# A change to a kernel

A Trainium2 kernel in raw Bass. Each change is traced through the code before it is run; then its result is given, and at the end why.

## The inputs

From the reference program:

~~~python
D_MODEL = 1024
BATCH = 1
SEQ = 1024
DEPTH = 1
HEAD_DIM = 64
N_Q_HEADS = 8
N_KV_HEADS = 2
Q_PER_KV = N_Q_HEADS // N_KV_HEADS
ATTN_WIDTH = N_Q_HEADS * HEAD_DIM
KV_WIDTH = N_KV_HEADS * HEAD_DIM
WINDOW = 128
BLOCK = 128
ROPE_THETA = 500000.0
ROT_DIM = HEAD_DIM // 4
POOL_WINDOWS = (2, 4, 8, 16)
N_POOL_GROUPS = len(POOL_WINDOWS)
POOL_WIDTH = D_MODEL - ATTN_WIDTH
POOL_GROUP_WIDTH = POOL_WIDTH // N_POOL_GROUPS
MIX_WIDTH = ATTN_WIDTH + POOL_WIDTH
IN_PROJ_WIDTH = ATTN_WIDTH + 2 * KV_WIDTH + POOL_WIDTH
D_FF = 2816
FFN_RESIDUAL_WEIGHT = 0.5
LN_EPS = 1e-5
DEEPNORM_ALPHA = (2.0 * DEPTH) ** 0.25
DEEPNORM_BETA = (8.0 * DEPTH) ** -0.25
N_SUBLAYERS = 3
ADA_WIDTH = 3 * N_SUBLAYERS * D_MODEL
NEG_INF = -1e30
kernel_name = "hymba_swa_sink_multiscale_pool_macaron_deepnorm_adaln"
_drawn_inputs = setup_inputs
def setup_inputs(seed: int = 0) -> dict:
    key = jax.random.key(seed)
    ks = jax.random.split(key, 24)
    L, D = DEPTH, D_MODEL
    def nrm(k, shape, scale):
        return jax.random.normal(k, shape, jnp.float32) * scale
    v_cols = jnp.ones((IN_PROJ_WIDTH,), jnp.float32).at[
        ATTN_WIDTH + KV_WIDTH:ATTN_WIDTH + 2 * KV_WIDTH].set(DEEPNORM_BETA)
    return {
        "x": nrm(ks[0], (BATCH, SEQ, D), 1.0),
        "c": nrm(ks[1], (BATCH, D), 1.0),
        "w_ada": nrm(ks[2], (L, D, ADA_WIDTH), 0.1 * D ** -0.5),
        "b_ada": nrm(ks[3], (L, ADA_WIDTH), 0.01),
        "ffn1_w1": nrm(ks[4], (L, D, D_FF), D ** -0.5),
        "ffn1_w3": nrm(ks[5], (L, D, D_FF), D ** -0.5),
        "ffn1_w2": nrm(ks[6], (L, D_FF, D), DEEPNORM_BETA * D_FF ** -0.5),
        "ln1_g": 1.0 + nrm(ks[7], (L, D), 0.05),
        "ln1_b": nrm(ks[8], (L, D), 0.05),
        "w_in": nrm(ks[9], (L, D, IN_PROJ_WIDTH), D ** -0.5) * v_cols,
        "b_in": nrm(ks[10], (L, IN_PROJ_WIDTH), 0.01),
        "attn_sinks": nrm(ks[11], (L, N_Q_HEADS), 0.5),
        "w_pool": nrm(ks[12], (L, N_POOL_GROUPS, POOL_GROUP_WIDTH, POOL_GROUP_WIDTH), POOL_GROUP_WIDTH ** -0.5),
        "pool_scale": 1.0 + nrm(ks[13], (L, POOL_WIDTH), 0.1),
        "w_out": nrm(ks[14], (L, MIX_WIDTH, D), DEEPNORM_BETA * MIX_WIDTH ** -0.5),
        "b_out": nrm(ks[15], (L, D), 0.01),
        "ln2_g": 1.0 + nrm(ks[16], (L, D), 0.05),
        "ln2_b": nrm(ks[17], (L, D), 0.05),
        "ffn2_w1": nrm(ks[18], (L, D, D_FF), D ** -0.5),
        "ffn2_w3": nrm(ks[19], (L, D, D_FF), D ** -0.5),
        "ffn2_w2": nrm(ks[20], (L, D_FF, D), DEEPNORM_BETA * D_FF ** -0.5),
        "ln3_g": 1.0 + nrm(ks[21], (L, D), 0.05),
        "ln3_b": nrm(ks[22], (L, D), 0.05),
    }
def setup_inputs(seed=0):
    import zlib
    import numpy as np
    out = dict(_drawn_inputs(seed))
    spreads = {}
    factors = {'b_ada': 8.0, 'b_in': 21.408, 'attn_sinks': 30.059, 'b_out': 7.036}
    for name, (base, spread) in spreads.items():
        noise = np.random.default_rng([zlib.crc32(name.encode()), seed]).standard_normal(out[name].shape)
        drawn = base * np.exp(spread * noise) if base else spread * noise
        out[name] = __import__('jax').numpy.asarray(drawn.astype(out[name].dtype))
    for name, factor in factors.items():
        out[name] = (out[name] * factor).astype(out[name].dtype)
    return out
~~~

## The kernel

This version passes the check below. Parts that the changes do not touch are left out, as marked.

~~~python
import concourse.bass as bass
from concourse import mybir
from contextlib import ExitStack
P = 128
D = 1024
S = 1024
H = 512
KC = D // P
FF = 2816
ITER = FF // (2 * P)
HEAD = 64
NH = 8
WIN = (2, 4, 8, 16)
PAD = 16
ALPHA = 2.0 ** 0.25
EPS = 1e-5
# ... lines 17 to 21 left out
MIX0 = 2 * ITER
ADA_EARLY = 2
ADA_UNITS = NVEC - ADA_EARLY
V_BADA, V_LN, V_BOUT, V_BIN, V_PS = 0, 72, 120, 128, 138
NV = 142
C_A, C_B, C_AG, C_AB, C_GATE, C_N = 0, 8, 16, 24, 32, 40
# ... lines 28 to 32 left out
NZ = 10
OUT0 = 2 * NZ
OUT_DMAS = 3
def pair_dmas(n):
    if n < MIX0 or n >= PAIR0[1]:
        return 2
    m = 2 * (n - MIX0)
    if m < OUT0:
        return sum(Z_DMAS[Z_ORDER[m // NZ][m % NZ + j][0]] for j in range(2))
# ... lines 42 to 47 stand in the diff
def layer(nc, t, o_out):
    f32, f32r, u32 = mybir.dt.float32, mybir.dt.float32r, mybir.dt.uint32
    ALU, ACT, AX = mybir.AluOpType, mybir.ActivationFunctionType, mybir.AxisListType
# ... lines 51 to 60 left out
    u_hi = at("u_hi", [P, KC, S], f32r)
    u_lo = at("u_lo", [P, KC, S], f32r)
    acc = at("acc", [P, KC, S], f32)
    w_raw = [at(f"w_raw{s}", [P, 2, KC, P], f32) for s in range(2)]
    w_hi = [at(f"w_hi{s}", [P, 2, KC, P], f32r) for s in range(2)]
    w_lo = [at(f"w_lo{s}", [P, 2, KC, P], f32r) for s in range(2)]
    hid = at("hid", [P, 4, PAD + H], f32)
    scratch = at("scratch", [P, 3, D], f32)
    ident = at("ident", [P, P], f32)
    ones = at("ones", [P, P], f32)
    mean_w = at("mean_w", [P, P], f32)
    vec = at("vec", [P, NV], f32)
    mods = at("mods", [P, NVEC * KC], f32)
    coef = at("coef", [P, 4 * C_N], f32)
# ... lines 75 to 77 left out
    var_eps = small[:, 4:8]
# ... lines 79 to 110 left out
    with ctx:
        ps = ctx.enter_context(nc.psum_tensor("ps", [P, 8, H], f32))
        def sem(name):
            return ctx.enter_context(nc.semaphore(name))
# ... lines 115 to 125 left out
        ab_done, silu_ok, g_ok, gh_ok, gl_ok = (sem(n) for n in ("ab_done", "silu_ok", "g_ok", "gh_ok", "gl_ok"))
        f_done, f_used = sem("f_done"), sem("f_used")
        ada_tile = [sem("ada_tile0"), sem("ada_tile1")]
        ada_acc, ada_red = sem("ada_acc"), sem("ada_red")
        ln_sum, ln_mean, ln_cent, ln_sq, sq_used = (sem(n) for n in ("ln_sum", "ln_mean", "ln_cent", "ln_sq", "sq_used"))
        ln_var, ln_veps, ln_rstd, ln_diag, ln_bc, ln_t = (sem(n) for n in ("ln_var", "ln_veps", "ln_rstd", "ln_diag", "ln_bc", "ln_t"))
        u32_ok, uh_ok, ul_ok, acc_ok = (sem(n) for n in ("u32_ok", "uh_ok", "ul_ok", "acc_ok"))
        z_done, z_used, o_used = sem("z_done"), sem("z_used"), sem("o_used")
        sink_in, tab_in, rope_in, mask_ok, sink_ok = sem("sink_in"), sem("tab_in"), sem("rope_in"), sem("mask_ok"), sem("sink_ok")
        shuf_ok, rope_s, rope_c, rope_ok = sem("shuf_ok"), sem("rope_s"), sem("rope_c"), sem("rope_ok")
        v_t, v_ok = sem("v_t"), sem("v_ok")
        pad_ok, win_ok, diff_ok, carry_ok = sem("pad_ok"), sem("win_ok"), sem("diff_ok"), sem("carry_ok")
        pool_done, ph_ok, pl_ok = sem("pool_done"), sem("ph_ok"), sem("pl_ok")
# ... lines 139 to 145 stand in the diff
        def new_input(st, c):
            if st == 0:
                return acc[:, c, tok(1)]
            return x_u32[:, c % 2] if st == 1 else scratch[:, 1 + c % 2, 0:H]
# ... lines 150 to 152 left out
        def load_ffn_pair(sp, f, i, j):
            for a, w in enumerate((w1[f], w3[f])):
                src = w.rearrange("(k p) n -> p k n", p=P)[:, :, bass.ds(i * (2 * P) + j * P, P)]
                sp.dma_start(w_raw[j][:, a], src).then_inc(raw_in[j], 16)
        def load_w2(sp, f, i):
            src = w2[f].rearrange("(m j p) n -> m p j n", p=P, j=2)[bass.ds(i, 1)]
            sp.dma_start(w2_raw[:, :, :], src.rearrange("m p j n -> (m p) j n")).then_inc(w2_in, 16)
        def load_mix_pair(sp, n):
            for j in range(2):
                m = 2 * (n - MIX0) + j
                dst = w_raw[n % 2][:, j]
                if m < OUT0:
                    kind, c = Z_ORDER[m // NZ][m % NZ]
                    src = t["w_in"].rearrange("(k p) n -> p k n", p=P)
# ... lines 167 to 173 left out
                else:
                    col = (m - OUT0) % KC * P
                    wo = t["w_out"][:, col:col + P]
                    for a in range(2):
                        src = wo[a * 4 * HEAD:(a + 1) * 4 * HEAD].rearrange("(c d) n -> d c n", d=HEAD)
# ... lines 179 to 183 left out
        def _(sp):
# ... lines 185 to 210 left out
            for n in range(MIX0 + 2, PAIR0[1]):
                sp.wait_ge(wl_ok, n - 1)
                load_mix_pair(sp, n)
            for j in range(2):
                sp.wait_ge(wl_ok, PAIR0[1] + j - 1)
                load_ffn_pair(sp, 1, 0, j)
            sp.wait_ge(yl_ok, 16)
            sp.wait_ge(pl_ok, 8)
            load_w2(sp, 1, 0)
            with sp.Fori(0, ITER - 1) as i:
# ... lines 221 to 227 stand in the diff
                sp.wait_ge(stored[s], 16 * (2 * KC // 4))
        @block.gpsimd
        def _(pool):
            pool.memset(ident[:, :], 0.0).then_inc(small_ok, 1)
            pool.memset(ones[:, :], 1.0).then_inc(small_ok, 1)
            pool.memset(mean_w[:, :], 1.0 / D).then_inc(small_ok, 1)
# ... lines 234 to 271 left out
        def split_product(pe, out, w_h, w_l, x_h, x_l, start, stop):
            pe.matmul(out, w_h, x_h, start=start, stop=False)
            pe.matmul(out, w_h, x_l, start=False, stop=False)
# ... lines 275 to 295 stand in the diff
                    pe.wait_ge(w2l_ok, 2 * (ITER * f + i) + 2)
                for d in range(d0, d1):
                    above(pe, f_used, 2 * KC * (ITER * f + i) + KC * h + d - 1)
                    out = ps[:, 4 + d % 2]
                    for j in range(2):
                        mm = split_product(pe, out, w2_hi[:, j, d * P:(d + 1) * P], w2_lo[:, j, d * P:(d + 1) * P],
                                           g_hi[:, h, j], g_lo[:, h, j], j == 0, j == 1)
                    mm.then_inc(f_done, 1)
            def ada_reduce(i):
                pe.wait_ge(ada_acc, KC * i + KC)
                for c in range(KC):
# ... lines 307 to 313 stand in the diff
                for b in range(4):
                    mm = pe.matmul(ps[:, 7, b:b + 1], scratch[:, 0, H + b * P:H + (b + 1) * P], mean_w[:, 0:1], start=True, stop=True)
                mm.then_inc(ln_var, 1)
            def spread(s):
                pe.wait_ge(ln_diag, s + 1)
                pe.matmul(ps[:, 7], ones[:, :], scratch[:, 1, 0:H], start=True, stop=True).then_inc(ln_bc, 1)
            pe.wait_ge(const_ok, 1)
            pe.wait_ge(c_in, 16)
            pe.transpose(ps[:, 3, 0:KC], c_rows[:, :], ident[0:KC, 0:KC]).then_inc(c_tr, 1)
# ... lines 323 to 325 left out
            def x_transpose(r):
                h, c = r // KC, r % KC
                above(pe, ul_ok, r - 3)
                for b in range(4):
                    mm = pe.transpose(ps[:, 4 + r % 4, b * P:(b + 1) * P], x_nat[:, 4 * h + b, c * P:(c + 1) * P], ident[:, :])
                mm.then_inc(x_tr, 1)
            for v in (1, 0):
                pe.wait_ge(early_acc[v], KC)
                for c in range(KC):
                    mm = pe.matmul(ps[:, 3, v * KC + c:v * KC + c + 1], acc[:, v, c * P:(c + 1) * P], ones[:, 0:1], start=True, stop=True)
            mm.then_inc(mod0_ps, 1)
# ... lines 337 to 340 left out
            def ffn(f):
                if f == 0:
                    def more_x(r0, r1):
# ... lines 344 to 350 stand in the diff
                    up(0, 0, 1, 1)
                    ada_reduce(0)
# ... lines 353 to 362 stand in the diff
                def steady(i, ada):
                    up(f, i, 0, 0)
                    up(f, i, 1, 0)
                    down(f, i - 1, 1)
                    up(f, i, 0, 1)
# ... lines 368 to 374 left out
                with pe.Fori(ADA_UNITS if f == 0 else 1, ITER - 1) as i:
                    steady(i, False)
                i, s = ITER - 1, 4 * f
# ... lines 378 to 403 stand in the diff
                    mm = pe.transpose(ps[:, 4 + 2 * h, b * P:(b + 1) * P], v_tr[:, b * P:(b + 1) * P], ident[:, :])
                mm.then_inc(v_t, 1)
            def scores(n):
# ... lines 407 to 411 left out
                for c in range(4):
                    out = ps[:, 2 + c // 2, c % 2 * 2 * P:(c % 2 + 1) * 2 * P]
                    k0, out = (0, out[:, P:]) if b == 0 else ((b - 1) * P, out)
                    mm = pe.matmul(out, q_sb[rows, c, q0:q0 + P], k_sb[rows, k0:(b + 1) * P], start=True, stop=True)
                mm.then_inc(sc_done, 1)
            def transposes(n):
                pe.wait_ge(prob_ok, n + 1)
                for c in range(4):
                    mm = pe.transpose(ps[:, 4, c * P:(c + 1) * P], probs[:, c], ident[:, :])
                mm.then_inc(t_done, 1)
            def values(n):
# ... lines 423 to 426 left out
                mm = pe.matmul(ps[:, 5], v_sb[:, b], pt[:, 0], start=True, stop=(b == 0))
                if b > 0:
                    mm = pe.matmul(ps[:, 5], v_sb[:, b - 1], pt[:, 1], start=False, stop=True)
                mm.then_inc(pv_done, 1)
            def pool_mix(r):
                pe.wait_ge(diff_ok, r + 1)
                pe.wait_ge(tab_in, 32)
# ... lines 434 to 456 stand in the diff
                    v_transposes(1)
                if 1 <= s <= 8:
# ... lines 459 to 471 left out
                if s >= 1:
                    values(7 + s)
# ... lines 474 to 498 stand in the diff
        @block.scalar
        def _(act):
            def w_split(n, slot, landed, used):
                if used is not None:
                    act.wait_ge(*used)
                act.wait_ge(raw_in[slot], landed)
                act.activation(w_hi[slot][:, :, :, :], w_raw[slot][:, :, :, :], ACT.Copy).then_inc(wh_ok, 1)
            def w2_split(f, i):
                above(act, f_done, 2 * KC * (ITER * f + i))
                act.wait_ge(w2_in, 16 * (ITER * f + i + 1))
                for j in range(2):
                    act.activation(w2_hi[:, j], w2_raw[:, j], ACT.Copy).then_inc(w2h_ok, 1)
            def silu(f, i, j, h):
                e = 4 * (ITER * f + i) + 2 * h + j
                act.wait_ge(ab_done, 2 * e + 1)
                act.activation(hid[:, j, 0:H], ps[:, 2 * j], ACT.Silu).then_inc(silu_ok, 1)
            def gate_hi(f, i, j, h):
                e = 4 * (ITER * f + i) + 2 * h + j
# ... lines 517 to 543 stand in the diff
                    (1, 4, t["b_in"][:, 512:IN_W], 6), (1, 10, t["pool_scale"], 4)]
            for r, row, src, n in rows:
                act.dma_start(vec_rows[r][row:row + n, :], src.rearrange("a (n p) -> (a n) p", p=P)).then_inc(vec_in, 16)
            for a in range(2):
                src = t["b_in"][:, a * 256:(a + 1) * 256].rearrange("a (c d) -> (a c) d", d=HEAD)
                act.dma_start(vec_rows[1][0:4, a * HEAD:(a + 1) * HEAD], src).then_inc(vec_in, 16)
# ... lines 550 to 553 left out
            def ffn(f):
                st, s = 4 * f, 4 * f - 1
                last = ITER - 1
                if f == 0:
# ... lines 558 to 560 left out
                    for c in range(KC):
                        input_hi(1, c)
                        if c == 3:
                            silu(0, 0, 0, 0)
# ... lines 565 to 579 stand in the diff
                        gate_hi(f, i, j, 1)
                        w_split(None, j, raw_count(PAIR0[f] + j) + 32 * (i + 1),
                                (ab_done, 8 * (ITER * f + i) + 6 + 2 * j))
# ... lines 583 to 589 left out
                with act.Fori(1, last) as i:
                    steady(i)
                for j in range(2):
# ... lines 593 to 603 stand in the diff
                    w_split(MIX0 + 1, 1, raw_count(MIX0 + 1), (ab_done, 8 * last + 8))
            ffn(0)
            def next_pair(m):
                n = MIX0 + m // 2 + 2
                w_split(n, n % 2, raw_count(n), (z_done, m + 1))
            def drain(m):
                h = m // NZ
                kind, c = Z_ORDER[h][m % NZ]
                act.wait_ge(z_done, m + 1)
# ... lines 613 to 644 left out
            def attn_hi(n):
                b, rows = n // 2, slice(n % 2 * HEAD, (n % 2 + 1) * HEAD)
                act.wait_ge(pv_done, n + 1)
                act.activation(u_hi[rows, 0:4, b * P:(b + 1) * P], ps[rows, 5].rearrange("p (c q) -> p c q", c=4), ACT.Copy).then_inc(yh_ok, 1)
            def pool_hi(r):
                h, g = r // 4, r % 4
                act.wait_ge(pool_done, r + 1)
                act.activation(u_hi[:, 4 + g, tok(h)], ps[:, 7], ACT.Copy, scale=vec[:, V_PS + g:V_PS + g + 1]).then_inc(ph_ok, 1)
            for c in range(KC):
                input_hi(2, c)
# ... lines 655 to 660 stand in the diff
            next_pair(3)
            v_store(0)
# ... lines 663 to 669 left out
                    drain(7)
                    next_pair(7)
# ... lines 672 to 677 stand in the diff
                    exps(s)
                drain(NZ + s)
# ... lines 680 to 697 left out
            squares(2)
            next_pair(OUT0 + KC + 1)
            next_pair(OUT0 + KC + 3)
            for c in range(KC):
# ... lines 702 to 714 stand in the diff
            def w_low(slot, n):
                dve.wait_ge(wh_ok, n + 1)
                dve.tensor_tensor(w_lo[slot][:, :, :, :], w_raw[slot][:, :, :, :], w_hi[slot][:, :, :, :].bitcast(f),
                                  ALU.subtract).then_inc(wl_ok, 1)
            def w2_low(f_, i):
                for j in range(2):
                    dve.wait_ge(w2h_ok, 2 * (ITER * f_ + i) + j + 1)
                    dve.tensor_tensor(w2_lo[:, j], w2_raw[:, j], w2_hi[:, j].bitcast(f), ALU.subtract).then_inc(w2l_ok, 1)
            def gated(f_, i, j, h):
                e = 4 * (ITER * f_ + i) + 2 * h + j
                dve.wait_ge(silu_ok, e + 1)
                dve.wait_ge(ab_done, 2 * e + 2)
                above(dve, gl_ok, e - 1)
# ... lines 728 to 734 stand in the diff
                    dve.wait_ge(f_done, q + 1)
# ... lines 736 to 741 stand in the diff
                    above(dve, ada_red, i)
                    dve.tensor_scalar(scratch[:, 2], scratch[:, k % 2], c_act[:, k:k + 1], None, ALU.mult).then_inc(ada_acc, 1)
                else:
                    dve.wait_ge(ada_acc, KC * i + k)
                    dve.scalar_tensor_tensor(scratch[:, 2], scratch[:, k % 2], c_act[:, k:k + 1], scratch[:, 2],
                                             ALU.mult, ALU.add).then_inc(ada_acc, 1)
# ... lines 748 to 756 left out
            def coefs(st):
                cf = C_N * st
# ... lines 759 to 768 left out
                if st == 1:
                    bias = vec[:, V_BOUT:V_BOUT + KC]
                    coef_op(dve.tensor_tensor, small[:, 56:64], gate, bias, ALU.mult)
                    coef_op(dve.tensor_tensor, ab, ab, small[:, 56:64], ALU.add)
                else:
                    coef_op(dve.tensor_scalar, gate, gate, 0.5, None, ALU.mult)
# ... lines 775 to 830 stand in the diff
                    dve.wait_ge(ada_in[v * KC + k], 16)
                    if k == 0:
                        dve.tensor_scalar(acc[:, v], ada_sb[v][:, k], c_act[:, k:k + 1], None, ALU.mult).then_inc(early_acc[v], 1)
                    else:
                        dve.wait_ge(early_acc[v], k)
                        dve.scalar_tensor_tensor(acc[:, v], ada_sb[v][:, k], c_act[:, k:k + 1], acc[:, v],
                                                 ALU.mult, ALU.add).then_inc(early_acc[v], 1)
            dve.wait_ge(vec_t, 2)
            dve.tensor_copy(vec[:, :], ps[:, 2, 0:NV]).then_inc(vec_ok, 1)
# ... lines 840 to 847 left out
            def ffn(f_):
                last = ITER - 1
                if f_ == 0:
# ... lines 851 to 868 left out
                    ada_store(0)
                    dve.wait_ge(mod_ok, 2)
# ... lines 871 to 885 stand in the diff
                    if ada:
                        for k in range(6, KC):
                            ada_step(i, k)
                    gated(f_, i, 1, 1)
# ... lines 890 to 917 left out
                with dve.Fori(ADA_UNITS if f_ == 0 else 1, last) as i:
                    steady(i, False)
                s = 4 * f_
                gated(f_, last, 0, 0)
# ... lines 922 to 958 stand in the diff
                dve.wait_ge(rope_in, 32 * (h + 1))
                tmp = hid[:, r % 2, 0:H]
                above(dve, rope_ok, r - 1)
# ... lines 962 to 965 left out
                dve.tensor_tensor(tmp, tmp, rope[:, 1], ALU.mult).then_inc(rope_s, 1)
                dve.tensor_tensor(x, x, rope[:, 0], ALU.mult).then_inc(rope_c, 1)
# ... lines 968 to 976 left out
            def windows(r):
# ... lines 978 to 981 left out
                n, src = 1, x
# ... lines 983 to 1011 left out
            def softmax(n):
                kv = n % 2
                own = ps[:, 2:4].rearrange("p b (c k) -> p (b c) k", c=2)[:, :, P:2 * P]
# ... lines 1015 to 1035 left out
            def masked_t(n):
                dve.wait_ge(t_done, n + 1)
                above(dve, pv_done, n)
                for a in range(2):
                    dve.tensor_tensor(pt[:, a], ps[:, 4].rearrange("p (c q) -> p c q", c=4),
                                      own_t[:, a].unsqueeze(1).broadcast_to([P, 4, P]), ALU.mult).then_inc(pt_ok, 1)
            def attn_low(n):
                b, rows = n // 2, slice(n % 2 * HEAD, (n % 2 + 1) * HEAD)
                dve.wait_ge(yh_ok, n + 1)
                dve.tensor_tensor(u_lo[rows, 0:4, b * P:(b + 1) * P], ps[rows, 5].rearrange("p (c q) -> p c q", c=4),
                                  u_hi[rows, 0:4, b * P:(b + 1) * P].bitcast(f), ALU.subtract).then_inc(yl_ok, 1)
# ... lines 1047 to 1054 stand in the diff
            dve.wait_ge(f_used, 2 * KC * ITER)
            total(1)
            dve.memset(pool_in[:, :, 0:PAD], 0.0).then_inc(pad_ok, 1)
# ... lines 1058 to 1095 left out
            for s in range(9):
# ... lines 1097 to 1105 left out
                if s < 7 and s % 2 == 0:
                    next_pair(OUT0 + 1 + s)
                if s >= 5:
                    pool_low(s - 1)
                    if s < 8:
# ... lines 1111 to 1120 stand in the diff
            deviation(2)
            diagonal(2)
            out_residual(OUT0 + KC + 3)
            next_pair(OUT0 + KC + 3)
            input_chunks(4, 0, 3)
            out_residual(OUT0 + KC + 4)
            input_chunks(4, 3, 6)
            out_residual(OUT0 + KC + 5)
            next_pair(OUT0 + KC + 5)
            input_chunks(4, 6, KC)
# ... lines 1131 to 1144 stand in the diff
    import numpy as np
    rot = HEAD // 4
# ... lines 1147 to 1171 left out
~~~

## The check

Each version is built for the chip and then run in the instruction-level simulator with its race detector on. The run must end, and the outputs must be finite and agree with the reference within bounds. A version can fail by a data race, a semaphore race, a deadlock, NaN or inf, wrong values, a read of memory that it has not written, or a refusal by the build. The simulator fills memory that was never written with NaN and refuses most reads of bytes that still belong to an earlier tile. The race detector takes semaphore waits and drains, with what follows from them, as order. Queue order serves between TensorE's matmuls and transposes, except in the row-tile case below; on another engine it does not order a compute instruction's write after an earlier compute instruction's read, whatever the distance. It also counts as data races, when nothing orders them, two engines on one PSUM bank and 32-partition quadrant, reads included; two matmuls from different row tiles of one tiling mode into one bank and quadrant; and two Pool instructions in which different Q7 cores both read or both write the same 16 partitions, the cores being counted from each operand's start partition. A wait on an engine's compute instruction covers its earlier compute instructions. Most reads of SBUF or PSUM bytes last written under another tensor's name are refused, padding included.

## Change 1, to the kernel above

~~~diff
--- before.py
+++ after.py
@@ -42,6 +42,8 @@
     return 2 * OUT_DMAS
 def raw_count(n):
     return 16 * sum(pair_dmas(x) for x in range(n % 2, n + 1, 2))
+def sum_count(s):
+    return (KC - 1) * (s + 1) if s < 1 else (KC - 1) * s + 1
 def above(eng, sem, n):
     if not isinstance(n, int) or n > 0:
         eng.wait_ge(sem, n)
@@ -139,7 +141,8 @@
         sc_done, prev_ok, sel_ok, max_ok, neg_ok, sd_ok = (sem(n) for n in ("sc_done", "prev_ok", "sel_ok", "max_ok", "neg_ok", "sd_ok"))
         exp_ok, den_ok, rec_ok, prob_ok = sem("exp_ok"), sem("den_ok"), sem("rec_ok"), sem("prob_ok")
         t_done, pt_ok, pv_done, yh_ok, yl_ok = (sem(n) for n in ("t_done", "pt_ok", "pv_done", "yh_ok", "yl_ok"))
-        fin_ok, fin_t, fin_sb = sem("fin_ok"), sem("fin_t"), sem("fin_sb")
+        fin_ok, fin_t = sem("fin_ok"), sem("fin_t")
+        fin_sb = [sem("fin_sb0"), sem("fin_sb1")]
         stored = [sem(f"stored{i}") for i in range(4)]
         def tok(h):
             return slice(h * H, (h + 1) * H)
@@ -221,7 +224,7 @@
                 prefetch(1, i)
             for r in range(2 * KC):
                 h, c = r // KC, r % KC
-                sp.wait_ge(fin_sb, r + 1)
+                sp.wait_ge(fin_sb[r % 2], r // 2 + 1)
                 dst = o_out[h * H:(h + 1) * H, c * P:(c + 1) * P].rearrange("(b p) n -> p b n", p=P)
                 sp.dma_start(dst, w_raw[0][:, r % 4 // 2, 4 * (r % 2):4 * (r % 2) + 4]).then_inc(stored[r % 4], 16)
             for s in range(4):
@@ -275,21 +278,34 @@
             return pe.matmul(out, w_l, x_h, start=False, stop=stop)
         @block.tensor
         def _(pe):
-            def chunk_product(out, slot, a, h, stage=None):
+            def chunk_product(out, slot, a, h, inside=None):
                 for k in range(KC):
-                    if stage is not None:
-                        pe.wait_ge(ul_ok, KC * stage + k + 1)
                     mm = split_product(pe, out, w_hi[slot][:, a, k], w_lo[slot][:, a, k],
                                        u_hi[:, k, tok(h)], u_lo[:, k, tok(h)], k == 0, k == KC - 1)
+                    if inside and k in inside:
+                        inside[k]()
                 return mm
-            def up(f, i, j, h, stage=None, between=None):
+            def staged_product(out, slot, h, stage, done, inside=None):
+                for k in range(KC):
+                    pe.wait_ge(ul_ok, KC * stage + k + 1)
+                    for a in range(2):
+                        mm = split_product(pe, ps[:, out + a], w_hi[slot][:, a, k], w_lo[slot][:, a, k],
+                                           u_hi[:, k, tok(h)], u_lo[:, k, tok(h)], k == 0, k == KC - 1)
+                        if k == KC - 1:
+                            mm.then_inc(done, 1)
+                    if inside and k in inside:
+                        inside[k]()
+            def up(f, i, j, h, stage=None, between=None, inside=None):
                 e = 4 * (ITER * f + i) + 2 * h + j
                 pe.wait_ge(wl_ok, PAIR0[f] + 2 * i + j + 1)
                 above(pe, g_ok, e - 1)
-                chunk_product(ps[:, 2 * j], j, 0, h, stage).then_inc(ab_done, 1)
+                if stage is not None:
+                    staged_product(2 * j, j, h, stage, ab_done, inside)
+                    return
+                chunk_product(ps[:, 2 * j], j, 0, h).then_inc(ab_done, 1)
                 if between:
                     between()
-                chunk_product(ps[:, 2 * j + 1], j, 1, h).then_inc(ab_done, 1)
+                chunk_product(ps[:, 2 * j + 1], j, 1, h, inside).then_inc(ab_done, 1)
             def down(f, i, h, d0=0, d1=KC):
                 if d0 == 0:
                     pe.wait_ge(gl_ok, 4 * (ITER * f + i) + 2 * h + 2)
@@ -307,7 +323,7 @@
                     mm = pe.matmul(ps[:, 6, c:c + 1], scratch[:, 2, c * P:(c + 1) * P], ones[:, 0:1], start=True, stop=True)
                 mm.then_inc(ada_red, 1)
             def mean(s):
-                pe.wait_ge(ln_sum, s + 1)
+                pe.wait_ge(ln_sum, sum_count(s))
                 pe.matmul(ps[:, 6], mean_w[:, :], scratch[:, 0, 0:H], start=True, stop=True).then_inc(ln_mean, 1)
             def variance(s):
                 pe.wait_ge(sq_used, KC * (s + 1))
@@ -344,7 +360,8 @@
                         pe.wait_ge(x_in1, 16)
                         for r in range(r0, r1):
                             x_transpose(r)
-                    up(0, 0, 0, 0, stage=0, between=lambda: more_x(KC, KC + 4))
+                    up(0, 0, 0, 0, stage=0)
+                    more_x(KC, KC + 4)
                     up(0, 0, 1, 0, between=lambda: more_x(KC + 4, KC + 6))
                     more_x(KC + 6, 2 * KC)
                     up(0, 0, 0, 1, stage=1)
@@ -353,10 +370,8 @@
                     down(0, 0, 0)
                 else:
                     pe.wait_ge(o_used, 2 * KC)
-                    up(1, 0, 0, 0, stage=4)
-                    mean(3)
-                    up(1, 0, 1, 0, between=lambda: variance(3))
-                    spread(3)
+                    up(1, 0, 0, 0, stage=4, inside={0: lambda: mean(3)})
+                    up(1, 0, 1, 0, between=lambda: variance(3), inside={4: lambda: spread(3)})
                     down(1, 0, 0)
                     up(1, 0, 0, 1, stage=5)
                     up(1, 0, 1, 1)
@@ -378,26 +393,41 @@
                 up(f, i, 0, 0)
                 up(f, i, 1, 0)
                 down(f, i - 1, 1)
-                up(f, i, 0, 1)
-                down(f, i, 0)
-                up(f, i, 1, 1, between=lambda: mean(s))
+                up(f, i, 0, 1, between=lambda: down(f, i, 0), inside={2: lambda: mean(s)})
+                up(f, i, 1, 1)
+                variance(s)
                 down(f, i, 1, 0, 2)
-                variance(s)
-                down(f, i, 1, 2, 5)
                 spread(s)
-                down(f, i, 1, 5, KC)
+                if f == 0:
+                    down(f, i, 1, 2, KC)
+                else:
+                    down(f, i, 1, 2, 5)
+                    pe.wait_ge(g_ok, 8 * ITER)
+                    for d in range(5, KC):
+                        down(f, i, 1, d, d + 1)
+                        finish(d - 5)
+            def finish(r):
+                h, c = r // KC, r % KC
+                pe.wait_ge(fin_ok, r + 1)
+                above(pe, fin_sb[r % 2], r // 2)
+                for b in range(4):
+                    mm = pe.transpose(ps[:, r % 2, b * P:(b + 1) * P], acc[:, c, h * H + b * P:h * H + (b + 1) * P], ident[:, :])
+                mm.then_inc(fin_t, 1)
             ffn(0)
-            def project(m, stage=None):
+            def project(m, stage=None, inside=None):
                 if m < 2:
                     pe.wait_ge(g_ok, 4 * ITER)
                 elif m - 2 < OUT0:
-                    pe.wait_ge(z_used, m - 1)
+                    pe.wait_ge(z_used, m - 1 + (stage is not None))
                 else:
                     pe.wait_ge(o_used, m - 1 - OUT0)
                 if m % 2 == 0:
                     pe.wait_ge(wl_ok, MIX0 + m // 2 + 1)
                 h = m // NZ if m < OUT0 else (m - OUT0) // KC
-                chunk_product(ps[:, m % 2], m // 2 % 2, m % 2, h, stage).then_inc(z_done, 1)
+                if stage is not None:
+                    staged_product(0, m // 2 % 2, h, stage, z_done)
+                else:
+                    chunk_product(ps[:, m % 2], m // 2 % 2, m % 2, h, inside).then_inc(z_done, 1)
             def v_transposes(h):
                 pe.wait_ge(z_used, NZ * h + 2)
                 for b in range(4):
@@ -434,23 +464,25 @@
                 above(pe, pl_ok, r)
                 pe.matmul(ps[:, 7], w_pool[:, r % 4], hid[:, 2 + r % 2, PAD:], start=True, stop=True).then_inc(pool_done, 1)
             project(0, stage=2)
-            project(1)
-            mean(1)
-            for m in range(2, 5):
-                project(m)
-                if m == 3:
-                    v_transposes(0)
+            project(2, inside={3: lambda: mean(1)})
+            project(3)
+            v_transposes(0)
+            project(4)
+            project(5)
             variance(1)
-            project(5)
+            project(6)
             spread(1)
-            for m in range(6, NZ):
+            for m in range(7, NZ):
                 project(m)
             for s in range(NZ):
                 if 1 <= s <= 8:
                     transposes(s - 1)
                 if s < 8:
                     scores(s)
-                project(NZ + s, stage=3 if s == 0 else None)
+                if s == 0:
+                    project(NZ, stage=3)
+                elif s > 1:
+                    project(NZ + s)
                 if s < 4:
                     pool_mix(s)
                 if s == 3:
@@ -474,25 +506,22 @@
             pe.wait_ge(yl_ok, 16)
             pe.wait_ge(pl_ok, 8)
             for m in range(KC):
-                project(OUT0 + KC + m)
-                if m == 0:
-                    mean(2)
+                project(OUT0 + KC + m, inside={0: lambda: mean(2)} if m == 0 else None)
                 if m == 2:
                     variance(2)
                 if m == 3:
                     spread(2)
             ffn(1)
-            def finish(r):
-                h, c = r // KC, r % KC
-                pe.wait_ge(fin_ok, r + 1)
-                above(pe, fin_sb, r - 1)
+            finish(3)
+            mean(5)
+            for r in range(4, KC):
+                finish(r)
+            for c in range(KC):
+                pe.wait_ge(ln_sq, KC * 5 + c + 1)
                 for b in range(4):
-                    mm = pe.transpose(ps[:, r % 2, b * P:(b + 1) * P], acc[:, c, h * H + b * P:h * H + (b + 1) * P], ident[:, :])
-                mm.then_inc(fin_t, 1)
-            for r in range(KC):
-                finish(r)
-            mean(5)
-            variance(5)
+                    mm = pe.matmul(ps[:, 2 + b, 0:1], scratch[:, 1 + c % 2, H + b * P:H + (b + 1) * P], mean_w[:, 0:1],
+                                   start=(c == 0), stop=(c == KC - 1))
+                mm.then_inc(sq_used, 1)
             spread(5)
             for r in range(KC, 2 * KC):
                 finish(r)
@@ -517,27 +546,41 @@
                 act.wait_ge(g_ok, e + 1)
                 above(act, f_done, 2 * KC * (ITER * f + i - 1) + KC * h + KC)
                 act.activation(g_hi[:, h, j], hid[:, 2 + j, 0:H], ACT.Copy).then_inc(gh_ok, 1)
-            def squares(s):
+            def squares(s, c0=0, c1=KC):
                 h = s % 2
-                for c in range(KC):
+                for c in range(c0, c1):
                     act.wait_ge(ln_cent, KC * s + c + 1)
                     if c >= 2:
                         act.wait_ge(sq_used, KC * s + c - 1)
                     act.activation(scratch[:, 1 + c % 2, H:], acc[:, c, tok(h)], ACT.Square).then_inc(ln_sq, 1)
             def input_hi(st, c):
                 h, n, cf = st % 2, KC * st + c, C_N * (st // 2)
-                act.wait_ge(u32_ok, n + 1)
                 if st < 2:
+                    act.wait_ge(u32_ok, n + 1)
                     act.activation(acc[:, c, tok(h)], ps[:, 4 + (KC * h + c) % 4], ACT.Copy, scale=ALPHA).then_inc(acc_ok, 1)
-                else:
+                    act.activation(u_hi[:, c, tok(h)], new_input(st, c), ACT.Copy).then_inc(uh_ok, 1)
+                    return
+                a, b = (coef[:, cf + x + c:cf + x + c + 1] for x in (C_A, C_B))
+                act.wait_ge(ln_t, n - 2 * KC + 1)
+                act.wait_ge(ul_ok, n - 1)
+                act.activation(new_input(st, c), acc[:, c, tok(h)], ACT.Identity, bias=b, scale=a).then_inc(u32_ok, 1)
+                act.activation(u_hi[:, c, tok(h)], acc[:, c, tok(h)], ACT.Identity, bias=b, scale=a).then_inc(uh_ok, 1)
+            def keep(st, c0=0, c1=KC):
+                h, cf = st % 2, C_N * (st // 2)
+                for c in range(c0, c1):
+                    act.wait_ge(uh_ok, KC * st + c + 1)
                     act.activation(acc[:, c, tok(h)], acc[:, c, tok(h)], ACT.Identity, bias=coef[:, cf + C_AB + c:cf + C_AB + c + 1],
                                    scale=coef[:, cf + C_AG + c:cf + C_AG + c + 1]).then_inc(acc_ok, 1)
-                act.activation(u_hi[:, c, tok(h)], new_input(st, c), ACT.Copy).then_inc(uh_ok, 1)
+            def affine(h, c):
+                s = 4 + h
+                g, b = (vec[:, V_LN + (4 + v) * KC + c:V_LN + (4 + v) * KC + c + 1] for v in range(2))
+                act.wait_ge(ln_t, KC * s + c + 1)
+                act.activation(acc[:, c, tok(h)], acc[:, c, tok(h)], ACT.Identity, bias=b, scale=g).then_inc(fin_ok, 1)
             def finish(r):
                 act.wait_ge(fin_t, r + 1)
                 above(act, stored[r % 4], 16 * (r // 4))
                 act.activation(w_raw[0][:, r % 4 // 2, 4 * (r % 2):4 * (r % 2) + 4], ps[:, r % 2].rearrange("p (b n) -> p b n", b=4),
-                               ACT.Copy).then_inc(fin_sb, 1)
+                               ACT.Copy).then_inc(fin_sb[r % 2], 1)
             act.dma_start(c_rows[:, :], t["c"].rearrange("a (n p) -> (a n) p", p=P)).then_inc(c_in, 16)
             rows = [(0, 0, t["b_ada"], 72), (0, 72, t["ln1_g"], 8), (0, 80, t["ln1_b"], 8), (0, 88, t["ln2_g"], 8),
                     (0, 96, t["ln2_b"], 8), (0, 104, t["ln3_g"], 8), (0, 112, t["ln3_b"], 8), (0, 120, t["b_out"], 8),
@@ -565,15 +608,17 @@
                             gate_hi(0, 0, 0, 0)
                     w2_split(0, 0)
                 else:
+                    squares(3, 0, 4)
                     silu(1, 0, 0, 0)
                     gate_hi(1, 0, 0, 0)
                     w2_split(1, 0)
-                    squares(3)
+                    squares(3, 4, KC)
                 silu(f, 0, 1, 0)
                 gate_hi(f, 0, 1, 0)
                 if f == 1:
                     for c in range(KC):
                         input_hi(5, c)
+                    keep(5)
                 def half1(i):
                     for j in range(2):
                         silu(f, i, j, 1)
@@ -593,11 +638,12 @@
                     silu(f, last, j, 0)
                     gate_hi(f, last, j, 0)
                 w2_split(f, last)
+                squares(4 * f, 0, 4)
                 silu(f, last, 0, 1)
                 gate_hi(f, last, 0, 1)
                 if f == 0:
                     w_split(MIX0, 0, raw_count(MIX0), (ab_done, 8 * last + 6))
-                squares(4 * f)
+                squares(4 * f, 4, KC)
                 silu(f, last, 1, 1)
                 gate_hi(f, last, 1, 1)
                 if f == 0:
@@ -655,6 +701,7 @@
             drain(0)
             drain(1)
             next_pair(1)
+            keep(2)
             squares(1)
             drain(2)
             drain(3)
@@ -672,6 +719,7 @@
             drain(8)
             drain(9)
             next_pair(9)
+            keep(3)
             for s in range(NZ):
                 if s < 8:
                     before_scores(s)
@@ -702,13 +750,25 @@
                 input_hi(4, c)
                 if c == 3:
                     next_pair(OUT0 + KC + 5)
+            keep(4)
             next_pair(OUT0 + KC + 7)
             ffn(1)
-            for r in range(KC):
-                finish(r)
-            squares(5)
-            for r in range(KC, 2 * KC):
-                finish(r)
+            for c in range(KC):
+                affine(0, c)
+                if c in (2, 4):
+                    finish(c - 2)
+            finish(4)
+            for c in range(KC):
+                act.wait_ge(ln_cent, KC * 5 + c + 1)
+                act.wait_ge(sq_used, KC * 5 + c - 1)
+                act.activation(scratch[:, 1 + c % 2, H:], acc[:, c, tok(1)], ACT.Square).then_inc(ln_sq, 1)
+                if c == 1:
+                    finish(6)
+            affine(1, 0)
+            for c in range(1, KC):
+                affine(1, c)
+                if c % 2 == 1:
+                    finish(KC + c - 1)
         @block.vector
         def _(dve):
             f = f32
@@ -728,7 +788,16 @@
                 dve.tensor_tensor(hid[:, 2 + j, 0:H], hid[:, j, 0:H], ps[:, 2 * j + 1], ALU.mult).then_inc(g_ok, 1)
                 dve.wait_ge(gh_ok, e + 1)
                 dve.tensor_tensor(g_lo[:, h, j], hid[:, 2 + j, 0:H], g_hi[:, h, j].bitcast(f), ALU.subtract).then_inc(gl_ok, 1)
-            def residual(f_, i, h, d0=0, d1=KC):
+            def add_total(s, d, used):
+                if d == 0:
+                    return
+                dve.wait_ge(*used)
+                own = sum_count(s - 1) if s else 0
+                first = scratch[:, 0, 0:H] if d > 1 else acc[:, 0, tok(s % 2)]
+                above(dve, ln_mean, s)
+                above(dve, ln_sum, own + d - 1)
+                dve.tensor_tensor(scratch[:, 0, 0:H], first, acc[:, d, tok(s % 2)], ALU.add).then_inc(ln_sum, 1)
+            def residual(f_, i, h, d0=0, d1=KC, s=None):
                 cf = C_N * (0 if f_ == 0 else 2) + C_GATE
                 for d in range(d0, d1):
                     q = 2 * KC * (ITER * f_ + i) + KC * h + d
@@ -736,6 +805,8 @@
                     above(dve, f_used, q + 1 - KC)
                     dve.scalar_tensor_tensor(acc[:, d, tok(h)], ps[:, 4 + d % 2], coef[:, cf + d:cf + d + 1], acc[:, d, tok(h)],
                                              ALU.mult, ALU.add).then_inc(f_used, 1)
+                    if s is not None:
+                        add_total(s, d, (f_used, q + 1))
             def ada_step(i, k):
                 dve.wait_ge(ada_tile[k % 2], 16 * (4 * i + k // 2 + 1))
                 if k == 0:
@@ -775,56 +846,65 @@
             def total(s):
                 h = s % 2
                 dve.tensor_reduce(scratch[:, 0, 0:H], acc[:, :, tok(h)].rearrange("p c n -> p n c"), AX.X, ALU.add).then_inc(ln_sum, 1)
-            def centre(s):
+            def add_square(s, c):
+                sq, sq_sum = scratch[:, 1 + c % 2, H:], scratch[:, 0, H:]
+                dve.wait_ge(ln_sq, KC * s + c + 1)
+                if c == 0:
+                    dve.tensor_copy(sq_sum, sq).then_inc(sq_used, 1)
+                else:
+                    dve.wait_ge(sq_used, KC * s + c)
+                    dve.tensor_tensor(sq_sum, sq_sum, sq, ALU.add).then_inc(sq_used, 1)
+            def centre(s, c0=0, c1=KC, sums=True):
                 h = s % 2
                 dve.wait_ge(ln_mean, s + 1)
-                sq_sum = scratch[:, 0, H:]
-                def add_square(c):
-                    dve.wait_ge(ln_sq, KC * s + c + 1)
-                    sq = scratch[:, 1 + c % 2, H:]
-                    if c == 0:
-                        dve.tensor_copy(sq_sum, sq).then_inc(sq_used, 1)
-                    else:
-                        dve.wait_ge(sq_used, KC * s + c)
-                        dve.tensor_tensor(sq_sum, sq_sum, sq, ALU.add).then_inc(sq_used, 1)
-                for c in range(KC):
+                for c in range(c0, c1):
                     dve.tensor_tensor(acc[:, c, tok(h)], acc[:, c, tok(h)], ps[:, 6], ALU.subtract).then_inc(ln_cent, 1)
-                    if c >= 2:
-                        add_square(c - 2)
-                add_square(KC - 2)
-                add_square(KC - 1)
+                    if c >= 2 and sums:
+                        add_square(s, c - 2)
+                if c1 == KC and sums:
+                    add_square(s, KC - 2)
+                    add_square(s, KC - 1)
             def deviation(s):
-                dve.wait_ge(ln_var, s + 1)
-                dve.tensor_scalar(var_eps, ps[:, 7, 0:4], EPS, None, ALU.add).then_inc(ln_veps, 1)
+                if s < 5:
+                    dve.wait_ge(ln_var, s + 1)
+                else:
+                    dve.wait_ge(sq_used, KC * 6)
+                var = ps[:, 7, 0:4] if s < 5 else ps[:, 2:6, 0]
+                dve.tensor_scalar(var_eps, var, EPS, None, ALU.add).then_inc(ln_veps, 1)
             def diagonal(s):
                 dve.wait_ge(ln_rstd, s + 1)
                 dve.tensor_tensor(scratch[:, 1, 0:H].rearrange("p (b n) -> p b n", b=4),
                                   ident[:, :].unsqueeze(1).broadcast_to([P, 4, P]),
                                   rstd.unsqueeze(2).broadcast_to([P, 4, P]), ALU.mult).then_inc(ln_diag, 1)
-            def input_chunks(st, c0=0, c1=KC, tail=True):
+            def normal(s, c):
+                if c == 0:
+                    dve.wait_ge(ln_bc, s + 1)
+                src = acc[:, c, tok(s % 2)]
+                dve.tensor_tensor(src, src, ps[:, 7], ALU.mult).then_inc(ln_t, 1)
+            def input_chunks(st, c0=0, c1=KC):
                 h, cf = st % 2, C_N * (st // 2)
                 def low(c):
                     dve.wait_ge(uh_ok, KC * st + c + 1)
+                    dve.wait_ge(u32_ok, KC * st + c + 1)
                     dve.tensor_tensor(u_lo[:, c, tok(h)], new_input(st, c), u_hi[:, c, tok(h)].bitcast(f),
                                       ALU.subtract).then_inc(ul_ok, 1)
                 for c in range(c0, c1):
-                    a, b = (coef[:, cf + x + c:cf + x + c + 1] for x in (C_A, C_B))
                     if st < 2:
+                        a, b = (coef[:, cf + x + c:cf + x + c + 1] for x in (C_A, C_B))
                         dve.wait_ge(x_tr, KC * st + c + 1)
-                        src = ps[:, 4 + (KC * h + c) % 4]
+                        above(dve, ul_ok, KC * st + c - 1)
+                        dve.tensor_scalar(new_input(st, c), ps[:, 4 + (KC * h + c) % 4], a, b, ALU.mult, ALU.add).then_inc(u32_ok, 1)
                     else:
-                        s = st - 2
-                        if c == 0:
-                            dve.wait_ge(ln_bc, s + 1)
-                        src = acc[:, c, tok(h)]
-                        dve.tensor_tensor(src, src, ps[:, 7], ALU.mult).then_inc(ln_t, 1)
-                        dve.wait_ge(ln_t, KC * s + c + 1)
-                    above(dve, ul_ok, KC * st + c - 1)
-                    dve.tensor_scalar(new_input(st, c), src, a, b, ALU.mult, ALU.add).then_inc(u32_ok, 1)
+                        normal(st - 2, c)
                     if c >= 1:
                         low(c - 1)
                 if c1 == KC:
                     low(KC - 1)
+            def finish(r):
+                dve.wait_ge(fin_t, r + 1)
+                above(dve, stored[r % 4], 16 * (r // 4))
+                dve.tensor_copy(w_raw[0][:, r % 4 // 2, 4 * (r % 2):4 * (r % 2) + 4],
+                                ps[:, r % 2].rearrange("p (b n) -> p b n", b=4)).then_inc(fin_sb[r % 2], 1)
             dve.wait_ge(cact_ok, 1)
             for v in (1, 0):
                 for k in range(KC):
@@ -871,15 +951,21 @@
                     coef_op(dve.tensor_scalar, coef[:, C_GATE:C_GATE + KC], mods[:, 2 * KC:3 * KC], 1.0, None, ALU.add)
                     coef_op(dve.tensor_scalar, coef[:, C_GATE:C_GATE + KC], coef[:, C_GATE:C_GATE + KC], 0.5, None, ALU.mult)
                 else:
-                    total(3)
+                    centre(3, 0, 4)
                     gated(1, 0, 0, 0)
                     w2_low(1, 0)
-                    centre(3)
+                    centre(3, 4, KC)
                     deviation(3)
                     diagonal(3)
                     gated(1, 0, 1, 0)
-                    input_chunks(5)
-                    residual(1, 0, 0)
+                    input_chunks(5, 0, 2)
+                    dve.wait_ge(acc_ok, KC * 5)
+                    for c in range(KC):
+                        residual(1, 0, 0, c, c + 1)
+                        if c % 2 == 1 and c < 6:
+                            input_chunks(5, c // 2 + 2, c // 2 + 3)
+                    input_chunks(5, 5, KC)
+                    dve.wait_ge(acc_ok, KC * 6)
                 def half1(i, ada=False):
                     gated(f_, i, 0, 1)
                     w_low(0, PAIR0[f_] + 2 * i + 2)
@@ -922,37 +1008,32 @@
                 gated(f_, last, 1, 0)
                 residual(f_, last - 1, 1)
                 w2_low(f_, last)
+                residual(f_, last, 0, s=s)
+                centre(s, 0, 4)
                 gated(f_, last, 0, 1)
-                if f_ == 0:
-                    w_low(0, MIX0)
-                residual(f_, last, 0)
-                dve.wait_ge(f_used, 2 * KC * (ITER * f_ + last) + KC)
-                total(s)
-                centre(s)
+                centre(s, 4, KC)
                 gated(f_, last, 1, 1)
-                residual(f_, last, 1, 0, 2)
+                residual(f_, last, 1, 0, 1)
                 deviation(s)
                 diagonal(s)
-                residual(f_, last, 1, 2, 5)
                 if f_ == 0:
+                    residual(0, last, 1, 1, 4)
+                    w_low(0, MIX0)
+                    for c in range(4, KC):
+                        residual(0, last, 1, c, c + 1)
+                        input_chunks(2, c - 4, c - 3)
                     w_low(1, MIX0 + 1)
-                    input_chunks(2, 0, 3)
-                    residual(0, last, 1, 5, KC)
-                    input_chunks(2, 3, KC)
-                else:
-                    last_chunks(0, 0, 3)
-                    residual(1, last, 1, 5, KC)
-                    last_chunks(0, 3, KC)
-            def last_chunks(h, c0, c1):
-                s = 4 + h
-                for c in range(c0, c1):
-                    if c == 0:
-                        dve.wait_ge(ln_bc, s + 1)
-                    g, b = (vec[:, V_LN + (4 + v) * KC + c:V_LN + (4 + v) * KC + c + 1] for v in range(2))
-                    src = acc[:, c, tok(h)]
-                    dve.tensor_tensor(src, src, ps[:, 7], ALU.mult).then_inc(ln_t, 1)
-                    dve.wait_ge(ln_t, KC * s + c + 1)
-                    dve.tensor_scalar(src, src, g, b, ALU.mult, ALU.add).then_inc(fin_ok, 1)
+                    input_chunks(2, 4, KC)
+                else:
+                    residual(1, last, 1, 1, 3, s=5)
+                    for c in range(3, KC):
+                        residual(1, last, 1, c, c + 1, s=5)
+                        normal(4, c - 3)
+                        if c == 6:
+                            finish(1)
+                    for c in range(KC - 3, KC):
+                        normal(4, c)
+                    finish(3)
             ffn(0)
             def rotate(r, x):
                 h = r // 5
@@ -1047,8 +1128,10 @@
             def out_residual(m):
                 d, h = (m - OUT0) % KC, (m - OUT0) // KC
                 dve.wait_ge(z_done, m + 1)
+                dve.wait_ge(acc_ok, KC * (3 + h))
                 dve.scalar_tensor_tensor(acc[:, d, tok(h)], ps[:, m % 2], coef[:, C_N + C_GATE + d:C_N + C_GATE + d + 1],
                                          acc[:, d, tok(h)], ALU.mult, ALU.add).then_inc(o_used, 1)
+                add_total(2 + h, d, (o_used, m - OUT0 + 1))
             def next_pair(m):
                 n = MIX0 + m // 2 + 2
                 w_low(n % 2, n)
@@ -1111,10 +1194,9 @@
                         windows(s)
                 if s >= 1:
                     attn_low(7 + s)
-            dve.wait_ge(o_used, KC)
-            total(2)
+            centre(2, 0, 4)
             out_residual(OUT0 + KC)
-            centre(2)
+            centre(2, 4, KC)
             out_residual(OUT0 + KC + 1)
             next_pair(OUT0 + KC + 1)
             out_residual(OUT0 + KC + 2)
@@ -1131,14 +1213,19 @@
             out_residual(OUT0 + KC + 6)
             out_residual(OUT0 + KC + 7)
             next_pair(OUT0 + KC + 7)
-            dve.wait_ge(o_used, 2 * KC)
             ffn(1)
-            dve.wait_ge(f_used, 4 * KC * ITER)
-            total(5)
-            centre(5)
+            centre(5, 0, 2, sums=False)
+            finish(5)
+            centre(5, 2, 4, sums=False)
+            finish(7)
+            centre(5, 4, KC, sums=False)
             deviation(5)
             diagonal(5)
-            last_chunks(1, 0, KC)
+            for c in range(KC):
+                normal(5, c)
+                if c >= 3 and c % 2 == 1:
+                    finish(KC + c - 2)
+            finish(2 * KC - 1)
 _PARAMS = ["w_ada", "b_ada", "ffn1_w1", "ffn1_w3", "ffn1_w2", "ln1_g", "ln1_b", "w_in", "b_in", "attn_sinks", "w_pool",
            "pool_scale", "w_out", "b_out", "ln2_g", "ln2_b", "ffn2_w1", "ffn2_w3", "ffn2_w2", "ln3_g", "ln3_b"]
 def _tables():
~~~

### Trace

1. The hunks in order.
 - `sum_count(s)`: 7 for s=0, otherwise 7s+1.
 - `fin_sb` becomes two semaphores by parity of r; the store loop waits `fin_sb[r % 2]` at `r // 2 + 1`.
 - `chunk_product` gains `inside`; `staged_product` interleaves two PSUM banks per k. `up` and `project` use it.
 - `mean` waits on `sum_count(s)`.
 - PE order in `ffn(1)` opening, the ffn tail, `project` order, and PE `finish` inside the tail of ffn(1).
 - Scalar: `squares` split; `input_hi` for st≥2 computes u32 and u_hi itself; `keep` does the acc scaling; `affine`; `finish` for even r.
 - Vector: `add_total` replaces `total` except for s=1; `centre` split; `normal`; `finish` for odd r; stage 5 sums squares on PE in banks 2 to 5.

2. Counts of `ln_sum`. s=0: `residual(f_, last, 0, s=s)` gives d=1..7, 7 increments; `sum_count(0)`=7. s=1: `total(1)` gives 8; `sum_count(1)`=8. s=2: 15, s=3: 22, s=4: 29, s=5: 36. In `add_total`, s=2 has own = 8, so d=1 waits ln_sum 8, d=7 waits 14. For s=0, d=1 waits `above(...,0)`, skipped. The counts agree.

3. Does `add_total(s,0)` skip reading chunk 0 before it is written? For d=1 the wait is `(f_used, q+1)`, which covers earlier vector instructions, so chunk 0 is complete. The write to scratch[:,0,0:H] needs mean(s-1) to have read it: `above(dve, ln_mean, s)`. For s=3, ln_mean≥3 means mean(2) finished; PE's mean(2) is issued inside project(OUT0+KC+0) at k=0, where vector has done `centre(2)` before out_residual(OUT0+KC). No cycle there.

4. mean(2) needs ln_sum 15, produced by out_residual of m=OUT0..OUT0+7 with `wait_ge(acc_ok, KC*3)`. acc_ok counts: input_hi 16 for stages 0 and 1, keep(2) to 24, keep(3) to 32, keep(4) 40, keep(5) 48. out_residual for h=1 waits 32, which is keep(3). Both precede on the scalar queue. residual(1,0,0) waits `acc_ok, KC*5`=40, keep(4), and half 1 waits 48.

5. In keep(2) on acc, the vector write `normal` precedes; keep waits uh_ok, which follows the input_hi reads on the same queue. u32 reads acc too; a wait on uh_ok covers the earlier u32 instruction. Closed.

6. Is `new_input(st,c)` safe against overwrite? For st=2, buffer scratch[:,1+c%2,0:H]. At c the scalar write waits `ul_ok, n-1` = 8st+c-1, so low(c-2) is complete. For c=0 it waits 8st-1, meaning all but the last low of the prior stage, whose buffer is c=7 → slot 2; c=0 uses slot 1, and c=1 waits 8st. scratch[:,1,0:H] also holds the diagonal, read by spread; ln_t follows ln_bc. Closed. For the next diagonal at stage s, the vector itself had done all lows, and low's own reads are covered only if waited: diagonal(3) writes scratch[:,1,0:H] that low(6) of stage 4 read on the vector. An intervening wait is ln_rstd≥4, whose chain passes deviation(3) on vector, whose ln_veps wait covers earlier vector instructions. Closed.

7. Vector order versus scalar order at ffn(0)'s tail. Scalar: squares(0,0,4) waits ln_cent 1..4 and sq_used for c≥2: sq_used≥1 at c=2. Vector centre(0,0,4) does centre 0,1,2, add_square(0), centre 3, add_square(1). Scalar square 3 needs sq_used 2. Then gated(0,1) needs silu(0,1), queued after square 3. Good. centre(4..8): c=4 add_square(2), needing ln_sq 3, done. Add_square(4) needs square 4, queued after gate_hi(0,1) and w_split(MIX0), the latter waiting ab_done 8*last+6. PE: `up(f,i,0,1, between=down...)` gives ab_done 8last+5, then down, mean inside, 8last+6. centre needs mean, so all in reach.

8. Does mean(s) inside the second chunk of up(0,1) at k=2 deadlock? It needs ln_sum 7, hence f_done of down(f,i,0) all eight. Down is in `between`, before it. down waits gl_ok of 4*..+2 for h=0 (gated j=0,1) and w2l_ok; vector does both `gated(last,1,0)`, `residual(last-1,1)`, `w2_low` before. For down's f_done d needs f_used d-1: vector residual supplies. up(f,i,0,1) waits wl_ok PAIR0+2i+1 and g_ok e-1. Closed. Bank 6 for mean: other users are ada columns and earlier means; vector reads of bank 6 were centre of s-1.

9. up(f,i,1,1) needs g_ok e-1 = 4..+2, from gated(1,0), done. variance(s) waits sq_used 8(s+1): vector's add_squares finish in centre(s,4,KC), before gated(1,1). Scalar squares(4..8) precede silu(1,1). Scalar squares need only centre. down(1,0,2) waits gl_ok from gated(1,1), then f_used; vector residual(0,1), then deviation waiting ln_var (PE variance earlier). spread waits ln_diag, after down d=0,1: f_done d=1 needs f_used for d=0, present. Vector residual d=1.. then needs f_done. For f=0, input_chunks(2,0..) need ln_bc from spread, issued before down 2; down 2 needs f_used d=1, given. Good.

10. f=0: w_low(0, MIX0) occurs after residual d 1..3; scalar w_split(MIX0) earlier. total order on wl_ok: MIX0 then MIX0+1. The scalar w_split(MIX0+1) waits ab_done 8last+8, then input_hi(2,·) follow. Vector input_chunks(2,0,1): c=0 only `normal`, no low. c=1: normal(1), low(0) waits uh_ok, by scalar after w_split(MIX0+1). That needs no later vector step. Closed.

11. Does staged_product put two accumulation groups in separate banks? `up`: banks 2j and 2j+1; bank 1 was read by gated; its guard is `g_ok, e-1` before both. For project(0): banks 0,1, wait g_ok 4*ITER, covering all. `project(NZ, stage=3)` waits z_used NZ-1+1=NZ, so both banks are drained. Its w slot is m//2%2=5%2=1, with project(NZ) waiting wl_ok MIX0+6. project(NZ+1) is skipped by `elif s > 1`. z_done increments: two, in order. project(1) is skipped as well: after project(0), project(2). z_done waits ascending. project(2) waits g_ok? m=2: `m - 2 < OUT0`, z_used≥1. Bank 0 drained. Good. project(NZ) at s=0 precedes the drain of NZ; z_used up to NZ follows drains 8 and 9, both before. Good.

12. mean(1) inside project(2) at k=3: needs ln_sum 8, total(1) on vector after f_used complete. It is vector's first action after ffn(0). project(2) needs wl_ok MIX0+2, from next_pair(1) on scalar and vector, and z_used≥1 from drain(0). The vector lines after total(1) are left out, but scalar drains 0, 1, next_pair(1), keep(2), then squares(1), which need centre(1), needing mean(1). The vector's matching next_pair(1) against centre(1) lies in left-out lines 1058 to 1095; if centre(1) came before next_pair(1), a hang would follow. The former PE order had mean(1) after project(1), before project(2). The scalar queue having next_pair(1) before squares(1), with drains before, suggests the vector mirror, but the vector could hold centre before. These lines are unchanged, so the printed code does not decide it.

13. variance(1) moved later, to after project(5), as before; spread after project(6). Previously spread followed project(5). project(6) needs z_used 5 and wl_ok MIX0+4, next_pair(5), and vector diagonal(1) then stage 3 `input_chunks` need ln_bc. If vector put input_chunks(3) before diagonal(1), PE would hang; scalar's visible order drains 2,3 after squares(1), with input_hi(3) near drain 7. Left-out lines again; not decided.

14. ffn(1) opening. PE: up(1,0,0,0, stage=4) waits ul_ok 33 and so on; after k=0, mean(3) waits ln_sum 22, from out_residual(OUT0+KC+7). Vector performs out_residuals 6 and 7 before ffn(1), also input_chunks(4) all before; z_done for those precedes on PE. `pe.wait_ge(o_used, 2*KC)` holds first. Up also waits wl_ok PAIR0[1]+1, from next_pair(OUT0+KC+5), earlier. Then vector centre(3,0,4) before gated; scalar squares(3,0,4) before silu: consistent. up(1,0,1,0): first product, variance(3) between waits sq_used 32, vector centre(3,4,KC) after gated(1,0,0,0); scalar w2_split then squares(4..). w2_split needs no PE step ahead. spread(3) inside at k=4 of the second product: the call is `chunk_product(..., 1, h, inside)`, whose parameters are `(out, slot, a, h, inside)`; arguments `(ps[:, 2j+1], j, 1, h, inside)` match. spread needs ln_diag, vector diagonal before gated(1,0,1,0). Scalar rstd is inside squares or left-out code as earlier.

15. Vector then: input_chunks(5,0,2): normal 0, 1, low(0). Low needs uh_ok 41, scalar input_hi(5,0), after gate_hi(1,0,1,0), which needs vector gated's g_ok. Good. Scalar's `ul_ok, n-1`: c=0 39; c=1 40; c=2 41 by low(0); c=3 needs low(1), done in input_chunks(5,2,3). Then residual(1,0,0,c) waits acc_ok 40: keep(4), early. down(1,0,0) waits f_used; vector residual c gives it. Final wait acc_ok 48 comes after low(7), keep(5) after input_hi. Is squares' scratch sharing safe? Squares use the H: half. Closed.

16. ffn(1) tail, bank use. PE waits `g_ok, 8*ITER`: all silu products read banks 0..3. finish(r) uses banks 0/1, fin_ok from scalar affine(0,c), needing ln_t 8*4+c+1. ln_t numbering: stages s=0..3 give 32, s=4 from 33. PE after down 2..4, then d=5, finish(0), d=6, finish(1), d=7, finish(2). Vector: residual 1,2 then c=3 residual, normal(4,0); residual 4, normal 1; residual 5, normal 2; residual 6, normal 3, finish(1). finish(1) waits fin_t 2, PE finish(1) after down 6, needing fin_ok 2 from affine 1: normal 1, done. down 6 needs f_used for d=5, given. finish(2) on PE waits `fin_sb[0]`≥1, scalar finish(0) after affine(2), which needs normal 2, done. Then c=7: residual 7 needs down 7, which PE issues before finish(2). Good. normal 4..7, vector finish(3) waits fin_t 4: PE finish(3) waits fin_ok 4 and fin_sb[1]≥1, given.

17. PE then mean(5) needs ln_sum 36, done. finish(4): waits fin_sb[0]≥2: scalar finish(2) after affine(4), needing normal 4. Vector centre(5,0,2) waits ln_mean 6. PE finish(5) waits fin_sb[1]≥2 (vector finish(3)); vector finish(5) after centre 0,1. PE finish(6) waits fin_sb[0]≥3, scalar finish(4). PE finish(7) waits fin_sb[1]≥3, vector finish(5). Then PE square loop. Scalar: finish(4), c=0 waits `sq_used, KC*5-1` met, c=1 waits 40, then finish(6), c=2 waits sq_used 41: PE c=0 matmul. Good. sq_used switches from vector to PE increments: vector's last is 40, settled by ln_var chain before PE starts; waits ordered.

18. PE squares write banks 2 to 5, column 0, start at c=0 stop at c=7, one group per bank. Banks 4 and 5 were read by vector residuals; PE's order follows ln_sq≥41, from scalar after ln_cent, a vector increment after them. Banks 2, 3 read before g_ok 8*ITER. silu read precedes gated. ln_sq≥40+c+1 paces. deviation(5) reads `ps[:, 2:6, 0]`, shape [128,4], waiting sq_used 48. var_eps is [128,4]. Legal. spread(5) writes bank 7: vector normal(4,·) reads precede ln_diag. Scalar affine reads SBUF only.

19. Second-half finishes: fin_sb and `stored`. PE finish(8) waits fin_sb[0]≥4 (scalar finish(6)). Scalar: c odd runs finish(8+c-1): 8,10,12,14. Vector: c=3 finish(9), c=5 finish(11), c=7 finish(13), then 15. Vector c=3 finish(9) needs PE 9, fin_ok 10, affine(1,1), normal 1: done. PE finish(10) needs fin_sb[0]≥5: scalar finish(8) after affine 1. Scalar affine(1,2) needs normal 2, given. finish(11) at c=5 needs fin_ok 12, affine(1,3). Closed. PE's read of acc in finish(r<8) is half 0; no overwrite.

20. w_raw[0] as output stage: a `finish` writes it while ffn(1)'s last weights may be read. Scalar's and vector's reads of w_raw[0] (w_split, w_low) precede: g_ok from up ≥ wl_ok chain, and fin_t implies PE waited g_ok 8*ITER. SP loads landed earlier. `stored[r%4]` thresholds: 16*(r//4). Store r waits fin_sb[r%2]≥r//2+1; per-parity semaphores have a single incrementing engine each. Closed.

21. Race on acc half 0 chunk 0: `add_total` d=1 reads acc chunks after f_used; centre writes acc after ln_mean, which waited ln_sum. For s=5, ln_mean≥5 gate before writing scratch[:,0,0:H]; mean(4) done. variance(4) reads scratch[:,0,H:], another half.

22. On forecast, every printed wait is met and each new bank reader is ordered. The riskiest new access is the square sums in banks 2 to 5, closed by `pe.wait_ge(ln_sq, KC * 5 + c + 1)` behind the centring on vector. The remaining doubt is the unprinted vector order between `total(1)`, `next_pair(1)` and `centre(1)`. A pass is expected.

Verdict before the run: it passes the check (chance of passing: 72 in 100).

### Result

The version passed the check.

## Why change 1 passed

A near version deadlocked:

~~~text
DeadlockException: Deadlock detected!
simulate(): machine quiescent with 18 timeline(s) still parked — deadlock:
  The program has branches, so an instruction said to be still to come may never run.
  Core 0: DVE is stuck at I-7775 (TensorScalarPtr, kernel.py:870): ln
~~~

From that version to this one:

~~~diff
--- before.py
+++ after.py
@@ -866,5 +866,8 @@
                     add_square(s, KC - 1)
             def deviation(s):
-                dve.wait_ge(ln_var, s + 1)
+                if s < 5:
+                    dve.wait_ge(ln_var, s + 1)
+                else:
+                    dve.wait_ge(sq_used, KC * 6)
                 var = ps[:, 7, 0:4] if s < 5 else ps[:, 2:6, 0]
                 dve.tensor_scalar(var_eps, var, EPS, None, ALU.add).then_inc(ln_veps, 1)
~~~

The easiest place to break was the sixth layer norm's variance. The change removes `variance(5)` from the tensor queue and sums the squares by matmuls into `ps[:, 2 + b, 0:1]`, each group of four ending in `mm.then_inc(sq_used, 1)`. `ln_var` is incremented only in `variance(s)`, still called for s = 0 to 4, so it stops at 5. `deviation(5)` would need `ln_var` at 6.

The line that keeps it right is `dve.wait_ge(sq_used, KC * 6)`. Stages 0 to 4 leave `sq_used` at 40, the eight tensor increments bring it to 48, and `KC * 6` is 48, so `var = ... ps[:, 2:6, 0]` is read after the last accumulation.

The near version differs only in waiting `dve.wait_ge(ln_var, s + 1)` for every s. Its run parks the vector engine at I-7775, a `TensorScalarPtr`. By the diff's numbering, line 870 is the `tensor_scalar` in `deviation`; the name after it is cut at "ln", and the wait printed before that instruction is on `ln_var`. The other parked timelines likely follow, since `diagonal(5)` and `spread(5)` come after it. The rule comes from the code's counts: a wait must not ask for more than all the increments of its semaphore add up to.

On a chip. No chip run of this version is shown, and a pass in the simulator leaves that open.

The trace in hindsight. The forecast was right. Step 18 decided it: `deviation(5)` waits `sq_used` 48, which the code supplies; it did not note that `ln_var` ends at 5.

- Step 3, "vector has done `centre(2)`": only `centre(2, 0, 4)` precedes that residual.
- Step 8, "other users are ada columns and earlier means": `x_transpose` writes banks 4 to 7, and `v_transposes(1)` writes `ps[:, 4 + 2 * h, ...]`, which is bank 6 as well.
- Steps 9 and 16, "f_done d=1 needs f_used for d=0", "down 2 needs f_used d=1" and "down 6 needs f_used for d=5": `down` waits `f_used` at the count before its half plus `d - 1`, which is the residual of chunk d - 2, so each names one chunk too many; the true waits are weaker.
- Step 12, "wl_ok MIX0+2, from next_pair(1)": it comes from `w_low(1, MIX0 + 1)` in `ffn(0)`; `next_pair(1)` handles pair MIX0+2, so the feared hang does not follow.
- Step 13, "after project(5), as before": `variance(1)` formerly followed project(4). "wl_ok MIX0+4, next_pair(5)": `next_pair(3)` gives it.

Steps 12 and 13 rested on left-out vector lines; the pass settles both doubts. Step 14, "Scalar rstd is inside squares or left-out code", was a guess: the printed `squares` holds none.

To carry over. When a change replaces a call to the only helper that increments a semaphore, recount that semaphore against every wait left on it, and check that the moved wait counts the new producer's increments up to the last one.
